# A change to a kernel

A Trainium2 kernel in raw Bass. Each change is traced through the code before it is run; then its result is given, and at the end why.

## The inputs

From the reference program:

~~~python
D_MODEL = 2048
BATCH = 1
SEQ = 256
DEPTH = 1
CHUNK = 64
EPS = 1e-5
SSD_EXPAND = 2
SSD_D_INNER = SSD_EXPAND * D_MODEL
SSD_HEAD_DIM = 64
SSD_HEADS = SSD_D_INNER // SSD_HEAD_DIM
SSD_GROUPS = 8
SSD_HEADS_PER_GROUP = SSD_HEADS // SSD_GROUPS
SSD_STATE = 128
SSD_CONV = 4
SSD_CONV_DIM = SSD_D_INNER + 2 * SSD_GROUPS * SSD_STATE
MLA_HEADS = 16
MLA_Q_RANK = 512
MLA_KV_RANK = 512
MLA_NOPE = 128
MLA_ROPE = 64
MLA_V = 128
MLA_QK = MLA_NOPE + MLA_ROPE
ROPE_THETA = 10000.0
Q_BLOCK = 128
N_BRANCH = 2
PEER_HEADS = 8
PEER_N_KEYS = 128
PEER_EXPERTS = PEER_N_KEYS * PEER_N_KEYS
PEER_TOPK = 16
PEER_D_KEY = 256
PEER_HALF = PEER_D_KEY // 2
PEER_TOKEN_BLOCK = 128
DEEPNORM_ALPHA = (2 * DEPTH) ** 0.25
DEEPNORM_BETA = (8 * DEPTH) ** -0.25
IN_WIDTHS = (SSD_D_INNER, SSD_CONV_DIM, SSD_HEADS, MLA_Q_RANK, MLA_KV_RANK, MLA_ROPE, N_BRANCH * D_MODEL)
IN_DIM = sum(IN_WIDTHS)
IN_OFFSETS = tuple(int(v) for v in np.cumsum(IN_WIDTHS)[:-1])
~~~

The reference program's inputs, by name, type and shape:

~~~text
x: float32 [1, 256, 2048]
c: float32 [1, 2048]
positions: int32 [1, 256]
w_ada: float32 [1, 2048, 12288]
b_ada: float32 [1, 12288]
w_in: float32 [1, 2048, 15488]
b_gate: float32 [1, 4096]
conv_w: float32 [1, 4, 6144]
conv_b: float32 [1, 6144]
dt_bias: float32 [1, 64]
A_log: float32 [1, 64]
D_skip: float32 [1, 64]
ssd_norm_w: float32 [1, 4096]
w_ssd_out: float32 [1, 4096, 2048]
q_norm_w: float32 [1, 512]
w_uq: float32 [1, 512, 3072]
kv_norm_w: float32 [1, 512]
w_ukv: float32 [1, 512, 4096]
w_mla_out: float32 [1, 2048, 2048]
w_mix_out: float32 [1, 2048, 2048]
ln1_g: float32 [1, 2048]
ln1_b: float32 [1, 2048]
peer_w_q: float32 [1, 2048, 2048]
peer_keys_1: float32 [1, 128, 128]
peer_keys_2: float32 [1, 128, 128]
peer_u: float32 [1, 16384, 2048]
peer_v: float32 [1, 16384, 2048]
ln2_g: float32 [1, 2048]
ln2_b: float32 [1, 2048]
~~~

## The kernel

This version passes the check below. Parts that the changes do not touch are left out, as marked.

~~~python
import math
from contextlib import ExitStack
import numpy as np
import concourse.bass as bass
from concourse import mybir
F32 = mybir.dt.float32
F32R = mybir.dt.float32r
U32 = mybir.dt.uint32
I32 = mybir.dt.int32
ALU = mybir.AluOpType
ACT = mybir.ActivationFunctionType
AX_X = mybir.AxisListType.X
ds = bass.ds
P = 128
D = 2048
SEQ = 256
BLK = SEQ // P
DC = D // P
# ... lines 19 to 32 left out
SCALE = (NOPE + ROPE) ** -0.5
W = 512
# ... lines 35 to 51 left out
PC_NW, PC_CB, PC_BG, PC_ADA = COLS_T1 + 96, COLS_T2, COLS_T2 + 48, COLS_T2 + 80
# ... lines 53 to 60 left out
U_WQ, N_WQ = 202, 8
# ... lines 62 to 78 left out
        self.eng, self.sem, self.n, self.trips = eng, sem, 0, 0
# ... lines 80 to 82 left out
    def wait(self, but=0):
        self.eng.wait_ge(self.sem, self.trips + self.n - but)
    def link(self, ins):
        self.step(ins)
        self.wait()
    def enter(self, i, per, first=0):
        self.trips, self.per, self.at = i * per - first * per, per, self.n
# ... lines 90 to 92 left out
def build(nc, a, out, stop="all"):
    ctx = ExitStack()
    with ctx:
        KB = 1024
        def at(name, offset, shape, dt=F32):
            return nc.alloc_sbuf_tensor_at(name, shape, dt, offset=SBUF_START + int(offset))
# ... lines 99 to 104 left out
        def sem(name):
            return ctx.enter_context(nc.semaphore(name))
# ... lines 107 to 120 left out
        st = sm("st", [P, 64])
        acc = sm("acc", [P, 2, W])
# ... lines 123 to 126 left out
        raw = at("raw", 14 * KB, [P, 4, 4, W])
        whi = at("whi", 46 * KB, [P, 2, 4, W], F32R)
        wlo = at("wlo", 62 * KB, [P, 2, 4, W], F32R)
        h_hi = at("h_hi", 78 * KB, [P, DC, SEQ], F32R)
        h_lo = at("h_lo", 94 * KB, [P, DC, SEQ], F32R)
        adabc = at("adabc", 78 * KB, [P, 4, D])
        gate1, shift2, scale2, gate2 = (adabc[:, j, :] for j in range(4))
        premix = at("premix", 110 * KB, [P, DC, SEQ])
        h2 = at("h2", 110 * KB, [P, BLK, D])
        x_in = at("x_in", 126 * KB, [P, BLK, D])
# ... lines 137 to 146 left out
        h2_hi = at("h2_hi", 126 * KB, [P, DC, SEQ], F32R)
        h2_lo = at("h2_lo", 142 * KB, [P, DC, SEQ], F32R)
        ada_in = at("ada_in", 174 * KB, [P, 4, 4, W])
        ada2_in = at("ada2_in", 190 * KB, [P, 4, 2, W])
        adarow = at("adarow", 206 * KB, [1, W])
# ... lines 152 to 179 left out
        x_tok = at("x_tok", 164 * KB, [P, BLK, W])
        xdt = at("xdt", 168 * KB, [P, BLK, W])
        xend = at("xend", 172 * KB, [P, W])
        zs = at("zs", 174 * KB, [P, BLK, W])
        yg = at("yg", 178 * KB, [P, BLK, W])
        rad = at("rad", 182 * KB, [P, 2, 4, P])
        mt = at("mt", 186 * KB, [P, BLK, HG, P])
        cbm = at("cbm", 194 * KB, [P, 3, P])
        yjunk = at("yjunk", 196 * KB, [P, W])
        g0 = at("g0", 192 * KB, [P, DC, SEQ])
        yT_hi = at("yT_hi", 158 * KB, [P, 2 * DC, SEQ], F32R)
        gtmp = at("gtmp", 190 * KB, [P, W])
# ... lines 192 to 197 stand in the diff
        rrow = at("rrow", 14 * KB, [P, ROWS, D])
        score = at("score", 78 * KB, [P, BLK * PEER_HEADS, 2 * KEYS])
        scur = at("scur", 94 * KB, [P, 2, KEYS])
        swork = at("swork", 95 * KB, [P, 2, KEYS])
        cand = at("cand", 96 * KB, [P, TOPK, TOPK])
        cwork = at("cwork", 97 * KB, [P, TOPK * TOPK])
# ... lines 204 to 221 left out
        fin = at("fin", 192 * KB, [P, D])
        ps = ctx.enter_context(nc.psum_tensor("ps", [P, 2, 2, W], F32))
        aux = ctx.enter_context(nc.psum_tensor("aux", [P, 4, W], F32))
        auxf = aux[:, :, :].rearrange("p b n -> p (b n)")
        psf = ps[:, :, :, :].rearrange("p a b n -> p (a b n)")
        raw_full = [sem(f"raw_full{j}") for j in range(4)]
        hi_ready = sem("hi_ready")
        lo_ready = sem("lo_ready")
# ... lines 230 to 243 left out
        ada_in_ready = sem("ada_in_ready")
# ... lines 245 to 315 left out
        res_in = sem("res_in")
        h2_ready = sem("h2_ready")
        h2_turned = sem("h2_turned")
        h2_hi_ready = sem("h2_hi_ready")
        h2_split = sem("h2_split")
# ... lines 321 to 324 left out
        score_v = sem("score_v")
        h2_psum = sem("h2_psum")
        ln2_in = sem("ln2_in")
        expert_ready = sem("expert_ready")
        top_ready = sem("top_ready")
        gate_exp = sem("gate_exp")
# ... lines 331 to 338 stand in the diff
        fin_ready = sem("fin_ready")
        out_done = sem("out_done")
        held = sem("held")
        dve_step = sem("dve_step")
        act_step = sem("act_step")
        pool_step = sem("pool_step")
# ... lines 345 to 351 left out
        ada_rows = nc.dram_tensor("ada_rows", (1, ADA_ALL * W), F32, kind="Internal").ap()
        order = ["setup", "low", "att", "mla", "ssd", "g0", "so", "mix", "h2", "wq", "all"]
# ... lines 354 to 356 left out
        last_unit = {"setup": U_LOW, "low": U_ATT, "att": U_MLA, "mla": U_SSD, "ssd": U_G0, "g0": U_SO,
                     "so": U_MIX, "mix": U_WQ, "h2": U_WQ, "wq": U_END, "all": U_END}[stop]
# ... lines 359 to 362 left out
        def _(sp_):
            def load(base, j, i, per, src):
# ... lines 365 to 367 left out
                kcs, width = src.shape[1:]
                dst = raw[:, n % 4, :, 0:width] if kcs == 4 else \
                    raw[:, n % 4].rearrange("p a b -> p (a b)")[:, 0:kcs * width].rearrange(
                        "p (kc n) -> p kc n", kc=kcs)
                sp_.dma_start(dst, src).then_inc(raw_full[n % 4], 16)
            def small_in(dst, src):
                sp_.dma_start(dst, src).then_inc(params_in, 16)
# ... lines 375 to 393 left out
            def ada1_unit(i, u):
                sp_.wait_ge(ada_used, i * 8 + (u + 1))
                sp_.sem_inc(held, 1)
                sp_.dma_start(ada_in[:, u % 4], w_ada[:, 4 * (u % 4):4 * (u % 4) + 4, ds(i * 2 * W + (u // 4) * W, W)])\
# ... lines 398 to 407 left out
            if on("low"):
                for s, col in enumerate((COL_QA, COL_KVA)):
                    for q in range(4):
                        load(U_LOW, 4 * s + q, 0, 0, w_in[:, 4 * q:4 * q + 4, col:col + W])
                for k, col in enumerate((COL_DT, COL_KR)):
                    load(U_LOW, 8 + k, 0, 0, w_in[:, :, col:col + 64])
            if on("att"):
                with sp_.Fori(0, 4) as i:
# ... lines 416 to 419 left out
                    for q in range(4):
                        load(U_ATT, 4 + q, i, N_ATT, w_in[:, 4 * q:4 * q + 4, ds(i * W + (COL_G + D), W)])
            if on("mla"):
                with sp_.Fori(0, 2) as i:
                    for u in range(8):
                        load(U_MLA, u, i, N_MLA, w_mo[:, 4 * (u % 4):4 * (u % 4) + 4, ds(i * 2 * W + (u // 4) * W, W)])
            if on("ssd"):
                with sp_.Fori(0, 4) as i:
                    for g in range(2):
                        for q in range(4):
                            load(U_SSD, 10 * g + q, i, N_SSD,
                                 w_in[:, 4 * q:4 * q + 4, ds(i * 2 * W + (COL_X + g * W), W)])
                        for k, col in enumerate((COL_B, COL_C)):
                            load(U_SSD, 10 * g + 4 + k, i, N_SSD, w_in[:, :, ds(i * 2 * P + (col + g * P), P)])
                        for q in range(4):
                            load(U_SSD, 10 * g + 6 + q, i, N_SSD,
                                 w_in[:, 4 * q:4 * q + 4, ds(i * 2 * W + (COL_Z + g * W), W)])
            if on("g0"):
                with sp_.Fori(0, 2) as i:
                    for u in range(8):
                        load(U_G0, u, i, N_G0,
                             w_in[:, 4 * (u % 4):4 * (u % 4) + 4, ds(i * 2 * W + COL_G + (u // 4) * W, W)])
            if on("so"):
                with sp_.Fori(0, 2) as i:
                    for u in range(16):
                        load(U_SO, u, i, N_SO,
                             w_so[:, 4 * (u % 8):4 * (u % 8) + 4, ds(i * 2 * W + (u // 8) * W, W)])
            if on("mix"):
                with sp_.Fori(0, 2) as i:
                    for u in range(8):
                        load(U_MIX, u, i, N_MIX, w_mix[:, 4 * (u % 4):4 * (u % 4) + 4, ds(i * 2 * W + (u // 4) * W, W)])
            if on("wq"):
                with sp_.Fori(0, 2) as i:
                    for u in range(8):
                        load(U_WQ, u, i, N_WQ, w_pq[:, 4 * (u % 4):4 * (u % 4) + 4, ds(i * 2 * W + (u // 4) * W, W)])
            if not on("wq"):
                for k in range(2):
                    load(last_unit, k, 0, 0, w_in[:, 0:4, 0:W])
# ... lines 458 to 463 left out
        def _(pe):
# ... lines 465 to 467 left out
            def token_unit(base, j, i, per, x_hi, x_lo, k0, klast, outs, width=W, kcs=4, used=True):
# ... lines 469 to 483 left out
            def channel_unit(base, j, i, per, x_hi, x_lo, k0, klast, tiles, kcs=4, used=True, width=P):
                wait_unit(base, j, i, per)
                n = (base + j) % 2
                hi, lo = whi[:, n], wlo[:, n]
                if kcs != 4:
                    hi, lo = (w.rearrange("p a b -> p (a b)")[:, 0:kcs * width].rearrange(
                        "p (kc n) -> p kc n", kc=kcs) for w in (hi, lo))
                for kc in range(kcs):
                    k = k0 + kc
                    for o, c, first in tiles:
                        wh, wl = hi[:, kc, c:c + width], lo[:, kc, c:c + width]
                        mm(o, wh, x_hi[:, k, :], start=(k == 0 and first), stop=False, skip_group_check=True)
                        mm(o, wh, x_lo[:, k, :], start=False, stop=False, skip_group_check=True)
                        last = mm(o, wl, x_hi[:, k, :], start=False, stop=(k == klast), skip_group_check=True)
                if used:
                    last.then_inc(pe_used, 1)
            def slab_tiles(buf):
                return [(ps[:, buf, t // 2, (t % 2) * SEQ:(t % 2) * SEQ + SEQ], t * P, t % 2 == 0) for t in range(4)]
# ... lines 502 to 564 left out
            if on("att"):
                pe.wait_ge(cn_split, 2)
                pe.wait_ge(kpe_read, 1)
                with pe.Fori(0, 4) as i:
# ... lines 569 to 608 left out
                    channel_unit(U_ATT, 4, i, N_ATT, h_hi, h_lo, 0, DC - 1, slab_tiles(0))
# ... lines 610 to 623 left out
                    channel_unit(U_ATT, 5, i, N_ATT, h_hi, h_lo, 4, DC - 1, slab_tiles(0))
                    channel_unit(U_ATT, 6, i, N_ATT, h_hi, h_lo, 8, DC - 1, slab_tiles(0))
# ... lines 626 to 630 left out
                    channel_unit(U_ATT, 7, i, N_ATT, h_hi, h_lo, 12, DC - 1, slab_tiles(0))
# ... lines 632 to 638 left out
                    sum_slab(ps[:, 1, 1, :], 0, i)
            if on("mla"):
# ... lines 641 to 644 left out
                with pe.Fori(0, 2) as i:
                    pe.wait_ge(row_ready, i * 2 + (ADA_MLA + 1))
                    for s in range(2):
                        for q in range(4):
                            pe.wait_ge(o_split, q + 1)
                            channel_unit(U_MLA, 4 * s + q, i, N_MLA, oT_hi, oT_lo, 4 * q, DC - 1, slab_tiles(1 - s))
# ... lines 651 to 653 left out
            if on("ssd"):
                def ssd_pair(i, first):
                    for g in range(2):
# ... lines 657 to 665 left out
                        for q in range(4):
                            channel_unit(U_SSD, u + q, i, N_SSD, h_hi, h_lo, 4 * q, DC - 1, slab_tiles(bx))
# ... lines 668 to 674 left out
                        for k in range(2):
                            channel_unit(U_SSD, u + 4 + k, i, N_SSD, h_hi, h_lo, 0, DC - 1,
                                         [(ps[:, bb, k, 0:SEQ], 0, True)], kcs=DC)
                        zout = [ps[:, bx, b, :] for b in range(BLK)]
# ... lines 679 to 703 left out
                def turn_y(number):
                    pe.wait_ge(ytok_ready, number)
# ... lines 706 to 714 left out
            if on("g0"):
                for s in range(4):
                    for q in range(4):
                        channel_unit(U_G0, 4 * s + q, 0, 0, h_hi, h_lo, 4 * q, DC - 1, slab_tiles(1 - s % 2))
                        if (s, q) == (0, 2):
                            turn_y(GROUPS)
            if on("so"):
                with pe.Fori(0, 2) as i:
                    for s in range(2):
                        for q in range(8):
                            pe.wait_ge(yt_split, q // 2 + 1)
                            channel_unit(U_SO, 8 * s + q, i, N_SO, yT_hi, yT_lo, 4 * q, 2 * DC - 1, slab_tiles(1 - s))
            if on("mix"):
                with pe.Fori(0, 2) as i:
                    for s in range(2):
                        for q in range(4):
                            pe.wait_ge(mx_split, q + 1)
                            token_unit(U_MIX, 4 * s + q, i, N_MIX, mx_hi, mx_lo, 4 * q, DC - 1,
                                       [ps[:, 1 - s, b, :] for b in range(BLK)])
            if on("h2"):
                for b in range(BLK):
# ... lines 736 to 744 stand in the diff
                    if s >= 2:
                        pe.wait_ge(score_a, s - 1)
                        pe.wait_ge(score_v, s - 1)
                    for b in range(BLK):
                        for t in range(4):
                            last = mm(aux[:, 2 * (s % 2) + b, t * KEYS:t * KEYS + KEYS],
                                      qT[:, 4 * s + t, b * P:b * P + P], keysT[:, t % 2, :], start=True, stop=True)
# ... lines 752 to 758 stand in the diff
        @block.scalar
        def _(act):
            F = nc.scalar.activation
            S = Steps(act, act_step)
            def hi(base, j, i, per, cols_=W):
                n = base + j
                act.wait_ge(raw_full[n % 4], full_count(base, j, i, per))
                act.wait_ge(pe_used, i * per + (n + 1))
                F(whi[:, n % 2, :, 0:cols_], raw[:, n % 4, :, 0:cols_], ACT.Copy).then_inc(hi_ready, 1)
            def hi_flat(base, j, i, per, count):
# ... lines 769 to 771 left out
                F(whi[:, n % 2].rearrange("p a b -> p (a b)")[:, 0:count],
                  raw[:, n % 4].rearrange("p a b -> p (a b)")[:, 0:count], ACT.Copy).then_inc(hi_ready, 1)
            def slab_done(base, j, i, per):
                act.wait_ge(pe_used, i * per + (base + j + 3))
            def root(dst, src, scale):
                F(dst, src, ACT.Sqrt, bias=con[:, C_EPS:C_EPS + 1], scale=scale).then_inc(std_ready, 1)
# ... lines 778 to 787 stand in the diff
            F(anegA[:, :], anegA[:, :], ACT.Exp).then_inc(neg_a, 1)
            for b in range(BLK):
                norm_root(b + 1)
            for r in range(4):
                act.wait_ge(x_turned, r + 1)
                F(xnT[:, 4 * r:4 * r + 4, :].rearrange("p k t -> p (k t)"),
                  auxf[:, 1024 * (r % 2):1024 * (r % 2) + 1024], ACT.Copy).then_inc(xT_ready, 1)
# ... lines 795 to 801 left out
            for q in range(4):
                act.wait_ge(h_full, q + 1)
                F(h_hi[:, 4 * q:4 * q + 4, :], xnT[:, 4 * q:4 * q + 4, :], ACT.Copy).then_inc(h_hi_ready, 1)
            if on("low"):
                def sumsq(s):
                    for b in range(BLK):
                        if s or b:
                            act.wait_ge(sumsq_ready, 2 * s + b)
                        F(junk[:, :], ps[:, s, b, :], ACT.Square, accum_out=st[:, 32 + 2 * s + b:33 + 2 * s + b])\
                            .then_inc(sumsq_ready, 1)
                    act.wait_ge(sumsq_ready, 2 * s + 2)
                    root(st[:, 36 + 2 * s:38 + 2 * s], st[:, 32 + 2 * s:34 + 2 * s], 1.0 / RANK)
                def split_cn(s, norm_col, dst):
                    act.wait_ge(cn_turned, s + 1)
                    for t in range(RC):
                        F(dst[:, t, :], auxf[:, 1024 * s + t * SEQ:1024 * s + (t + 1) * SEQ], ACT.Copy,
                          scale=cols[:, norm_col + t:norm_col + t + 1]).then_inc(cn_hi_ready, 1)
# ... lines 819 to 829 left out
                for k in range(2):
                    slab_done(U_LOW, 8 + k, 0, 0)
                    F(dk[:, k, :], ps[0:64, 0, k, 0:SEQ], ACT.Copy).then_inc(dk_copied, 1)
# ... lines 833 to 838 left out
                F(kpeT[:, :], aux[:, 3, 0:SEQ], ACT.Copy).then_inc(kpe_read, 1)
            act.sem_inc(row_stored, 16)
            def ada2_bias(slab):
                act.wait_ge(row_stored, slab * 16 + 16)
                nc.scalar.dma_start(adarow[:, :], a["b_ada"][:, ds(slab * W + ADA1 * W, W)]).then_inc(bias_in, 16)
            def ada2_store(slab):
                act.wait_ge(row_ready, slab + 2)
                nc.scalar.dma_start(ada_rows[:, ds(slab * W, W)], adarow[:, :]).then_inc(row_stored, 16)
            if on("att"):
                with act.Fori(0, 4) as i:
# ... lines 849 to 852 left out
                    F(qn[:, 0:2, :].rearrange("p h t -> p (h t)"), ps[:, 1, 0, :], ACT.Copy)
                    F(qr[:, :, :, :].rearrange("p b h n -> p (b h n)"), ps[:, 0, 0, :], ACT.Copy).then_inc(qr_copied, 1)
# ... lines 855 to 857 left out
                    F(kn[:, 0:2, :].rearrange("p h t -> p (h t)"), aux[:, 2, :], ACT.Copy)
                    F(vt[:, 0, :], aux[:, 0, :], ACT.Copy).then_inc(att_evac_a, 1)
                    act.wait_ge(qpe_turned, i + 1)
                    F(qpeT[:, :, :].rearrange("p h t -> p (h t)"), ps[:, 1, 0, :], ACT.Copy).then_inc(qpe_read, 1)
                    hi(U_ATT, 6, i, N_ATT)
                    act.wait_ge(negmax_ready, i + 1)
                    for h in range(4):
                        for b in range(BLK):
                            c = slice(b * P, P + b * 2 * P)
                            last = F(probs[:, h, c], aux[:, h, c], ACT.Exp, bias=st[:, 8 + 4 * b + h:9 + 4 * b + h],
                                     scale=SCALE, accum_out=st[:, 16 + 4 * b + h:17 + 4 * b + h])
# ... lines 869 to 871 left out
                    for h in (0, 2):
                        act.wait_ge(probs_turned, i * 4 + (h + 1))
                        F(pT[:, h, :], aux[:, h, 0:3 * P], ACT.Copy).then_inc(pT_a, 1)
                    hi(U_ATT, 9, i, N_ATT)
                    slab_done(U_ATT, 7, i, N_ATT)
                    for t in range(4):
                        last = F(premix[:, ds(i * 4 + t, 1), :].rearrange("p a t -> p (a t)"),
                                 ps[:, 0, t // 2, (t % 2) * SEQ:(t % 2) * SEQ + SEQ], ACT.Sigmoid,
                                 bias=cols[:, ds(i * 4 + (PC_BG + DC + t), 1)])
                    last.then_inc(b_free, 1)
                    act.wait_ge(pv_done, i + 1)
                    F(oT[:, ds(i * 4, 4), :], aux[:, :, 0:SEQ], ACT.Copy).then_inc(o_read, 1)
                    ada2_store(i)
            if on("mla"):
                act.wait_ge(o_read, 4)
                for q in range(4):
                    F(oT_hi[:, 4 * q:4 * q + 4, :], oT[:, 4 * q:4 * q + 4, :], ACT.Copy).then_inc(o_hi_ready, 1)
# ... lines 889 to 898 left out
            def store_y(number, tile):
                act.wait_ge(yt_turned, number)
                for t in range(4):
                    last = F(yT[:, ds(tile + t, 1), :].rearrange("p a t -> p (a t)"),
                             auxf[:, t * SEQ:(t + 1) * SEQ], ACT.Copy, scale=cols[:, ds(tile + (PC_NW + t), 1)])
                last.then_inc(yt_stored, 1)
            if on("ssd"):
                def ssd_pair(i, first):
                    for g in range(2):
# ... lines 908 to 933 left out
                        F(x_tok[:, :, :].rearrange("p b n -> p (b n)"), auxf[:, 0:1024], ACT.Copy).then_inc(xt_ready, 1)
# ... lines 935 to 937 left out
                        F(zs[:, :, :], ps[:, 1 - g, :, :], ACT.Silu).then_inc(z_silu, 1)
                        act.wait_ge(yg_ready, grp + 1)
                        for b in range(BLK):
                            if b:
                                act.wait_ge(ysq_ready, grp * 2 + 1)
                            last = F(yjunk[:, :], yg[:, b, :], ACT.Square, accum_out=st[:, 40 + b:41 + b])
                            last.then_inc(ysq_ready, 1)
                        act.wait_ge(ysq_ready, grp * 2 + 2)
                        root(st[:, 42:44], st[:, 40:42], 1.0 / W)
# ... lines 947 to 950 left out
            if on("g0"):
                for s in range(4):
# ... lines 953 to 957 left out
                    for t in range(4):
                        last = F(g0[:, 4 * s + t, :], ps[:, 1 - s % 2, t // 2, (t % 2) * SEQ:(t % 2) * SEQ + SEQ],
                                 ACT.Sigmoid, bias=cols[:, PC_BG + 4 * s + t:PC_BG + 4 * s + t + 1])
# ... lines 961 to 964 left out
                    F(yT_hi[:, 8 * s:8 * s + 8, :], yT[:, 8 * s:8 * s + 8, :], ACT.Copy).then_inc(yt_hi, 1)
# ... lines 966 to 969 left out
            if on("mix"):
                act.wait_ge(pe_used, U_MIX + 2)
                for q in range(4):
                    act.wait_ge(premix_ready, 2 * q + 2)
                    F(mx_hi[:, 4 * q:4 * q + 4, :], premix[:, 4 * q:4 * q + 4, :], ACT.Copy).then_inc(mx_hi_ready, 1)
                with act.Fori(0, 2) as i:
# ... lines 976 to 994 stand in the diff
                    F(score[:, 2 * s:2 * s + 2, :].rearrange("p h k -> p (h k)"), aux[:, 2 * (s % 2), :], ACT.Copy)\
                        .then_inc(score_a, 1)
                for s in range(4):
                    for q in range(4):
                        if U_WQ + 4 * s + q + 2 < U_END:
                            hi(U_WQ, 4 * s + q + 2, 0, 0)
# ... lines 1001 to 1007 stand in the diff
                act.wait_ge(score_v, 4)
                act.wait_ge(score_a, 4)
                for b in range(BLK):
                    if b:
                        act.wait_ge(row_used, ROWS + 2 * TOPK * PEER_HEADS * b)
                    F(auxf, h2[:, b, :], ACT.Copy).then_inc(h2_psum, 1)
                    def gate(n_expr, k):
                        act.wait_ge(top_ready, n_expr)
                        F(gex[:, k, :], tval[:, k, :], ACT.Exp, bias=ngm[:, k:k + 1], accum_out=gsum[:, k:k + 1])\
# ... lines 1017 to 1020 left out
                        for k in range(2):
                            act.wait_ge(row_used, i * (4 * TOPK) + (ROWS + (PEER_HEADS * b + k) * 2 * TOPK + TOPK))
                            F(gel[:, k, :], dots[:, k, :], ACT.Gelu).then_inc(gelu_ready, 1)
                            if not (last_one and k == 1):
                                gate(i * 2 + (PEER_HEADS * b + k + 2), 1 - k)
                    with act.Fori(0, 4 - b) as i:
# ... lines 1027 to 1033 stand in the diff
            S = Steps(dve, dve_step)
            link = S.link
            def lo(base, j, i, per, cols_=W):
                n = base + j
                dve.wait_ge(hi_ready, i * per + (n + 1))
                V.tensor_tensor(wlo[:, n % 2, :, 0:cols_], raw[:, n % 4, :, 0:cols_],
                                whi[:, n % 2, :, 0:cols_].bitcast(F32), ALU.subtract).then_inc(lo_ready, 1)
            def lo_flat(base, j, i, per, count):
# ... lines 1042 to 1044 left out
                V.tensor_tensor(flat(wlo[:, n % 2]), flat(raw[:, n % 4]), flat(whi[:, n % 2]).bitcast(F32),
                                ALU.subtract).then_inc(lo_ready, 1)
            def slab_done(base, j, i, per):
                dve.wait_ge(pe_used, i * per + (base + j + 3))
            def rsqrt(cols_, number):
                dve.wait_ge(std_ready, number)
                link(V.reciprocal(cols_, cols_))
            def stats(src, b=0):
                for k in range(4):
                    S.step(V.bn_stats(bn[:, b, k, :], src[:, k * W:(k + 1) * W]))
            def moments(b=0):
                S.wait()
                V.bn_aggr(st[:, 44 + 4 * b:46 + 4 * b], bn[:, b].rearrange("p a b -> p (a b)")).then_inc(var_ready, 1)
            def normalise(dst, src, number):
                stats(src)
# ... lines 1060 to 1069 stand in the diff
            dve.sem_inc(ada3_used, 2)
            dve.sem_inc(row_ready, 1)
            dve.sem_inc(row_used, ROWS)
            dve.wait_ge(rows_turned, 1)
            V.tensor_copy(cols[:, :], aux[:, 0, 0:COLS_ALL]).then_inc(cols_ready, 1)
            dve.wait_ge(rows_turned, 2)
            V.tensor_copy(keysT[:, :, :].rearrange("p a b -> p (a b)"), aux[:, 1, 0:2 * KEYS]).then_inc(cols_ready, 1)
            dve.wait_ge(c_ready, 1)
            def ada_rows_in(acc_, tile, k0, count, used=None):
                for kc in range(count):
# ... lines 1080 to 1082 left out
                    else:
                        last = V.scalar_tensor_tensor(acc_, tile[:, kc, :], csil[:, k:k + 1], acc_, ALU.mult, ALU.add)
# ... lines 1085 to 1108 left out
            for k in range(2):
                link(V.tensor_scalar(turn[:, :, :], ang[:, :, :], 1 / (2 * math.pi), 0.25 * k, ALU.mult, ALU.add))
                link(V.tensor_scalar(turn[:, :, :], turn[:, :, :], 12582912.0, None, ALU.add))
                link(V.tensor_scalar(turn[:, :, :], turn[:, :, :], 12582912.0, None, ALU.subtract))
                src = ang
                for c in (c1, c2, c3):
                    link(V.scalar_tensor_tensor(angs[:, k], turn[:, :, :], -c, src[:, :, :] if src is ang else src,
                                                ALU.mult, ALU.add))
                    src = angs[:, k]
                link(V.tensor_scalar(angs[:, k], angs[:, k], k * math.pi / 2, 3.1415925, ALU.add, ALU.min))
# ... lines 1119 to 1123 left out
            link(V.tensor_tensor(adacol[:, :], ps[:, 1, 1, 0:2 * DC], cols[:, PC_ADA:PC_ADA + 2 * DC], ALU.add))
            link(V.tensor_scalar(adacol[:, DC:2 * DC], adacol[:, DC:2 * DC], 1.0, None, ALU.add))
            dve.wait_ge(xT_ready, 4)
            def h_low_part(q):
                dve.wait_ge(h_hi_ready, q + 1)
                V.tensor_tensor(h_lo[:, 4 * q:4 * q + 4, :], xnT[:, 4 * q:4 * q + 4, :],
                                h_hi[:, 4 * q:4 * q + 4, :].bitcast(F32), ALU.subtract).then_inc(h_ready, 1)
            for q in range(4):
                for k in range(4 * q, 4 * q + 4):
                    last = V.tensor_scalar(xnT[:, k, :], xnT[:, k, :], adacol[:, DC + k:DC + k + 1],
                                           adacol[:, k:k + 1], ALU.mult, ALU.add)
# ... lines 1135 to 1155 left out
            def ada2_row(bank, slab):
                dve.wait_ge(bias_in, slab * 16 + 16)
                dve.wait_ge(acc_summed, slab + (ADA1 + 3))
                V.tensor_tensor(adarow[:, :], bank[0:1, :], adarow[:, :], ALU.add).then_inc(row_ready, 1)
            if on("low"):
                def rms(s):
                    rsqrt(st[:, 36 + 2 * s:38 + 2 * s], s + 3)
                    if s:
                        dve.wait_ge(cn_turned, s)
                    for b in range(BLK):
                        last = V.tensor_scalar(cn[:, b, :], ps[:, s, b, :], st[:, 36 + 2 * s + b:37 + 2 * s + b],
                                               None, ALU.mult)
                        S.step(last) if b == 0 else last.then_inc(cn_ready, 1)
                def split_cn(s, norm_col, dst_hi, dst_lo):
                    for t in range(RC):
                        dve.wait_ge(cn_hi_ready, RC * s + (t | 1) + 1)
                        last = V.scalar_tensor_tensor(
                            dst_lo[:, t, :], auxf[:, 1024 * s + t * SEQ:1024 * s + (t + 1) * SEQ],
                            cols[:, norm_col + t:norm_col + t + 1], dst_hi[:, t, :].bitcast(F32),
                            ALU.mult, ALU.subtract)
# ... lines 1176 to 1192 left out
                link(V.tensor_tensor(sp[0][:, :, :], aux[:, 0:2, 0:HEADS], bc, ALU.add))
# ... lines 1194 to 1220 left out
            if on("att"):
                cosb, sinb = (t[:, :, :].unsqueeze(2).broadcast_to([P, BLK, 4, ROPE]) for t in (cos2, sin2))
                with dve.Fori(0, 4) as i:
# ... lines 1224 to 1247 left out
                    V.tensor_scalar(st[:, 8:16], st[:, 0:8], -SCALE, None, ALU.mult).then_inc(negmax_ready, 1)
# ... lines 1249 to 1268 left out
            if on("mla"):
                for q in range(4):
                    dve.wait_ge(o_hi_ready, q + 1)
                    V.tensor_tensor(oT_lo[:, 4 * q:4 * q + 4, :], oT[:, 4 * q:4 * q + 4, :],
                                    oT_hi[:, 4 * q:4 * q + 4, :].bitcast(F32), ALU.subtract).then_inc(o_split, 1)
                dve.wait_ge(b_free, 5)
                with dve.Fori(0, 2) as i:
                    S.enter(i, 4 + 2 * (DC - 1))
                    for s in range(2):
# ... lines 1278 to 1282 left out
                        for k in range(2):
                            m = premix[:, ds(i * 8 + (4 * s + 2 * k), 2), :]
                            S.step(V.tensor_tensor(m, ps[:, 1 - s, k, :].rearrange("p (k t) -> p k t", t=SEQ), m,
# ... lines 1286 to 1288 left out
            if on("ssd"):
                SSD_STEPS = 25 + DC - 1
                def ssd_pair(i, first):
                    for g in range(2):
# ... lines 1293 to 1301 left out
                        def conv(tiles):
                            for dst, src, tile in tiles:
                                S.step(V.tensor_scalar(dst, src, cols[:, ds(tile + PC_CW[3], 1)],
                                                       cols[:, ds(tile + PC_CB, 1)], ALU.mult, ALU.add))
                            for j in (2, 1, 0):
                                s = 3 - j
                                for t, (dst, src, tile) in enumerate(tiles):
                                    S.wait(len(tiles) - 1 - (t if j == 0 else 0))
                                    last = V.scalar_tensor_tensor(dst[:, s:SEQ], src[:, 0:SEQ - s],
                                                                  cols[:, ds(tile + PC_CW[j], 1)], dst[:, s:SEQ],
                                                                  ALU.mult, ALU.add)
                                    S.step(last) if j else last.then_inc(conv_done, 1)
                        slab_done(U_SSD, u + 3, i, N_SSD)
                        conv([(xc[:, t, :], ps[:, 1 - g, t // 2, (t % 2) * SEQ:(t % 2) * SEQ + SEQ],
# ... lines 1316 to 1318 left out
                        conv([(bcT[:, 0, :], ps[:, g, 0, 0:SEQ], i * 2 + (32 + g))])
                        lo(U_SSD, u + 7, i, N_SSD)
                        slab_done(U_SSD, u + 5, i, N_SSD)
                        conv([(bcT[:, 1, :], ps[:, g, 1, 0:SEQ], i * 2 + (40 + g))])
# ... lines 1323 to 1345 left out
                        link(V.tensor_tensor(y1, y1, aux[:, 1, :], ALU.add))
                        S.step(V.tensor_tensor(y1, y1, x_tok[:, 1, :], ALU.add))
                        S.step(V.tensor_tensor(yg[:, 0, :], aux[:, 0, :], x_tok[:, 0, :], ALU.add))
# ... lines 1349 to 1352 left out
                        rsqrt(st[:, 42:44], grp + 5)
                        for b in range(BLK):
                            last = V.tensor_scalar(yg[:, b, :], yg[:, b, :], st[:, 42 + b:43 + b], None, ALU.mult)
# ... lines 1356 to 1363 left out
            if on("g0"):
                for s in range(4):
# ... lines 1366 to 1369 left out
                    V.tensor_tensor(yT_lo[:, y8, :], yT[:, y8, :], yT_hi[:, y8, :].bitcast(F32), ALU.subtract)\
                        .then_inc(yt_split, 1)
            if on("so"):
                dve.wait_ge(g0_ready, 4)
                with dve.Fori(0, 2) as i:
                    S.enter(i, 4)
                    for s in range(2):
# ... lines 1377 to 1379 left out
                        for k in range(2):
                            m = ds(i * 8 + (4 * s + 2 * k), 2)
                            gt = gtmp[:, :].rearrange("p (k t) -> p k t", t=SEQ)
                            link(V.tensor_tensor(gt, ps[:, 1 - s, k, :].rearrange("p (k t) -> p k t", t=SEQ),
                                                 g0[:, m, :], ALU.mult))
                            V.tensor_tensor(premix[:, m, :], premix[:, m, :], gt, ALU.add).then_inc(premix_ready, 1)
                            dve.wait_ge(premix_ready, i * 4 + (2 * s + k + 1))
                S.leave(2)
            if on("mix"):
                for q in range(4):
                    dve.wait_ge(mx_hi_ready, q + 1)
                    V.tensor_tensor(mx_lo[:, 4 * q:4 * q + 4, :], premix[:, 4 * q:4 * q + 4, :],
                                    mx_hi[:, 4 * q:4 * q + 4, :].bitcast(F32), ALU.subtract).then_inc(mx_split, 1)
                dve.wait_ge(res_in, 16 * 4)
                dve.wait_ge(ada_in_ready, 16 * 4)
                with dve.Fori(0, 2) as i:
                    S.enter(i, 12)
                    for s in range(2):
# ... lines 1398 to 1400 left out
                        c = ds(i * 2 * W + s * W, W)
                        for b in range(BLK):
                            link(V.scalar_tensor_tensor(mtmp[:, :], gate1[:, c], 1.0, ps[:, 1 - s, b, :],
                                                        ALU.add, ALU.mult))
                            link(V.scalar_tensor_tensor(x1[:, b, c], x1[:, b, c], ALPHA, mtmp[:, :],
                                                        ALU.mult, ALU.add))
                            S.step(V.bn_stats(bn[:, b, ds(i * 2 + s, 1), :].rearrange("p a n -> p (a n)"),
# ... lines 1408 to 1437 stand in the diff
                def top16(vals, idx, src, work):
                    dve.sem_inc(held, 1)
                    link(V.max(vals[:, 0:8], src))
                    dve.sem_inc(held, 1)
                    link(V.max_index(idx[:, 0:8], vals[:, 0:8], src))
                    dve.sem_inc(held, 1)
                    link(V.match_replace(work, vals[:, 0:8], src, NEG))
# ... lines 1445 to 1453 left out
                def top_pairs(k):
                    link(V.tensor_copy(sidf[:, :, :], sidx[:, :, :]))
                    link(V.tensor_tensor(cand[:, :, :], sval[:, 0, :].unsqueeze(2).broadcast_to([P, TOPK, TOPK]),
                                         sval[:, 1, :].unsqueeze(1).broadcast_to([P, TOPK, TOPK]), ALU.add))
                    top16(tval[:, k, :], tpos, cand[:, :, :].rearrange("p a b -> p (a b)"), cwork[:, :])
                def top_experts(k):
# ... lines 1460 to 1462 left out
                    for s in range(2):
# ... lines 1464 to 1467 left out
                        link(V.tensor_reduce(tsel[:, s, :], onehot[:, :, :], AX_X, ALU.add))
                    link(V.scalar_tensor_tensor(eidf[:, :], tsel[:, 0, :], float(KEYS), tsel[:, 1, :], ALU.mult, ALU.add))
# ... lines 1470 to 1480 left out
                for s in range(4):
                    for q in range(4):
                        if U_WQ + 4 * s + q + 2 < U_END:
                            lo(U_WQ, 4 * s + q + 2, 0, 0)
                        if s and q == 2:
                            score_out(s - 1)
                        if (s, q) == (2, 0):
                            dve.wait_ge(score_a, 1)
                            top_sides(0)
                        if (s, q) == (2, 2):
                            top_pairs(0)
# ... lines 1492 to 1498 stand in the diff
                dve.wait_ge(ln2_in, 32)
                dve.wait_ge(qT_a, 4)
                for b in range(BLK):
                    link(V.memset(psf, 0.0))
                    dve.wait_ge(h2_psum, b + 1)
                    dve.wait_ge(score_a, 4)
                    base = b * PEER_HEADS * 2 * TOPK
                    def pair(i, last_one, i_sem):
                        for k in range(2):
                            r0 = base + k * 2 * TOPK
                            for e in range(TOPK):
                                row = use_row(r0, e, i_sem)
                                last = V.tensor_tensor_reduce(row, row, auxf, 1.0, 0.0, ALU.mult, ALU.add,
# ... lines 1512 to 1518 left out
                            link(V.reciprocal(st[:, 48 + k:49 + k], gsum[:, k:k + 1]))
                            dve.wait_ge(gelu_ready, i_sem * 2 + (PEER_HEADS * b + k + 1))
                            link(V.scalar_tensor_tensor(wgt[:, k, :], gel[:, k, :], st[:, 48 + k:49 + k],
                                                        gex[:, k, :], ALU.mult, ALU.mult))
                            for e in range(TOPK):
# ... lines 1524 to 1526 left out
                                V.scalar_tensor_tensor(psf, row, wgt[:, k, e:e + 1], psf, ALU.mult, ALU.add)\
# ... lines 1528 to 1537 left out
                    link(V.scalar_tensor_tensor(fin[:, :], gate2, 1.0, psf, ALU.add, ALU.mult))
                    link(V.scalar_tensor_tensor(fin[:, :], x1[:, b, :], ALPHA, fin[:, :], ALU.mult, ALU.add))
                    link(normalise(fin[:, :], fin[:, :], 17 + b))
                    link(V.tensor_tensor(fin[:, :], fin[:, :], ln2[:, 0, :], ALU.mult))
                    V.tensor_tensor(fin[:, :], fin[:, :], ln2[:, 1, :], ALU.add).then_inc(fin_ready, 1)
        @block.gpsimd
        def _(pool):
            G = nc.gpsimd
            S = Steps(pool, pool_step)
            def ada2(slab, q, in_ssd=False):
                for e in range(2):
# ... lines 1549 to 1553 left out
                    G.dma_start(ada2_in[:, 2 + e if in_ssd else j % 4],
                                w_ada[:, 2 * j:2 * j + 2, ds(slab * W + ADA1 * W, W)])\
# ... lines 1556 to 1561 left out
            if on("ssd"):
# ... lines 1563 to 1566 left out
                with pool.Fori(0, 4) as i:
                    S.enter(i, 4)
                    for g in range(2):
# ... lines 1570 to 1572 left out
                        for k in range(4):
# ... lines 1574 to 1576 left out
                            G.tensor_tensor(rad[:, k % 2, :, :], upper.unsqueeze(1).broadcast_to([P, 4, P]),
# ... lines 1578 to 1583 left out
                        for b in range(BLK):
                            S.step(G.tensor_tensor(v3(xdt[:, b, :]), v3(x_tok[:, b, :]),
                                                   per_head(dtv[:, b, ds(hd, HG)]), ALU.mult))
                        S.wait()
                        G.tensor_tensor(v3(xend[:, :]), v3(xdt[:, 0, :]), per_head(toend[:, ds(hd, HG)]), ALU.mult)\
                            .then_inc(xdt_ready, 1)
                        for b in range(BLK):
                            last = G.tensor_tensor(v3(x_tok[:, b, :]), v3(x_tok[:, b, :]),
# ... lines 1592 to 1596 left out
            if on("mix"):
                pool.wait_ge(pe_used, U_SO + 2)
                pool.wait_ge(row_stored, 16 * (ADA_ALL + 1))
                for k in range(4):
                    G.dma_start(adabc[:, k, :], ada_rows[:, k * D:(k + 1) * D].broadcast_to([P, D]))\
                        .then_inc(ada_in_ready, 16)
                pool.wait_ge(premix_ready, 8)
                for b in range(BLK):
                    G.dma_start(x1[:, b, :], a["x"][0, b * P:(b + 1) * P, :]).then_inc(res_in, 16)
# ... lines 1606 to 1616 stand in the diff
                    G.dma_start(ln2[:, k, :], a[n].broadcast_to([P, D])).then_inc(ln2_in, 16)
                for b in range(BLK):
                    base = b * PEER_HEADS * 2 * TOPK
                    def pair(i):
                        for k in range(2):
                            pool.wait_ge(expert_ready, i * 2 + (PEER_HEADS * b + k + 1))
                            for s, table in enumerate(("peer_u", "peer_v")):
                                for e in range(TOPK):
# ... lines 1625 to 1631 left out
                                    G.indirect_dma_start(
# ... lines 1633 to 1641 left out
def kernel(**inputs):
# ... lines 1643 to 1650 left out
    out = nc.dram_tensor("out", (1, SEQ, D), F32, kind="ExternalOutput").ap()
# ... lines 1652 to 1654 left out
~~~

## The check

Each version is built for the chip and then run in the instruction-level simulator with its race detector on. The run must end, and the outputs must be finite and agree with the reference within bounds. A version can fail by a data race, a semaphore race, a deadlock, NaN or inf, wrong values, a read of memory that it has not written, or a refusal by the build. The simulator fills memory that was never written with NaN and refuses most reads of bytes that still belong to an earlier tile. The race detector takes semaphore waits and drains, with what follows from them, as order. Queue order serves between TensorE's matmuls and transposes, except in the row-tile case below; on another engine it does not order a compute instruction's write after an earlier compute instruction's read, whatever the distance. It also counts as data races, when nothing orders them, two engines on one PSUM bank and 32-partition quadrant, reads included; two matmuls from different row tiles of one tiling mode into one bank and quadrant; and two Pool instructions in which different Q7 cores both read or both write the same 16 partitions, the cores being counted from each operand's start partition. A wait on an engine's compute instruction covers its earlier compute instructions. Most reads of SBUF or PSUM bytes last written under another tensor's name are refused, padding included.

## Change 1, to the kernel above

~~~diff
--- before.py
+++ after.py
@@ -192,6 +192,7 @@
         x1 = at("x1", 158 * KB, [P, BLK, D])
         ln1 = at("ln1", 174 * KB, [P, 2, D])
         mtmp = at("mtmp", 190 * KB, [P, W])
+        ln2_junk = at("ln2_junk", 126 * KB, [P, D])
         qT = at("qT", 192 * KB, [P, DC, SEQ])
         ln2 = at("ln2", 174 * KB, [P, 2, D])
         ROWS = 8
@@ -331,8 +332,8 @@
         gelu_ready = sem("gelu_ready")
         row_full = [sem(f"row_full{j}") for j in range(ROWS)]
         row_used = sem("row_used")
-        offset_ready = sem("offset_ready")
-        normed = sem("normed")
+        scale_plus = sem("scale_plus")
+        ln2_step = sem("ln2_step")
         x1_ready = sem("x1_ready")
         var_ready = sem("var_ready")
         std_ready = sem("std_ready")
@@ -736,9 +737,9 @@
                     pe.wait_ge(h2_ready, b + 1)
                     for t in range(DC):
                         last = nc.tensor.transpose((auxf, psf)[b][:, t * P:t * P + P], h2[:, b, t * P:t * P + P], ident)
-                    last.then_inc(h2_turned, 1)
+                        if t % 4 == 3:
+                            last.then_inc(h2_turned, 1)
             if on("wq"):
-                pe.wait_ge(h2_split, BLK)
                 def scores(s):
                     pe.wait_ge(qT_a, s + 1)
                     pe.wait_ge(qT_v, s + 1)
@@ -752,7 +753,9 @@
                     last.then_inc(score_done, 1)
                 for s in range(4):
                     for q in range(4):
-                        channel_unit(U_WQ, 4 * s + q, 0, 0, h2_hi, h2_lo, 4 * q, DC - 1, slab_tiles(1 - s % 2))
+                        if s == 0:
+                            pe.wait_ge(h2_split, BLK * max(2, q + 1))
+                        channel_unit(U_WQ, 4 * s + q, 0, 0, h2_hi, h2_lo, 4 * q, DC - 1, slab_tiles(s % 2))
                         if s and q == 1:
                             scores(s - 1)
                 scores(3)
@@ -778,10 +781,6 @@
             def norm_root(number, b=0):
                 act.wait_ge(var_ready, number)
                 root(st[:, 46 + 4 * b:47 + 4 * b], st[:, 45 + 4 * b:46 + 4 * b], 1.0)
-            def apply_norm(dst, src, b, number):
-                act.wait_ge(offset_ready, number)
-                F(dst, src, ACT.Identity, bias=st[:, 47 + 4 * b:48 + 4 * b], scale=st[:, 46 + 4 * b:47 + 4 * b])\
-                    .then_inc(normed, 1)
             act.wait_ge(cols_ready, 1)
             F(csil[:, :], cols[:, PC_C:PC_C + DC], ACT.Silu).then_inc(c_ready, 1)
             act.wait_ge(params_in, 16 * 18)
@@ -976,19 +975,24 @@
                     for u in range(8):
                         hi(U_MIX, u + 2, i, N_MIX)
             if on("h2"):
-                for n in range(2 * BLK):
-                    if n < 2:
-                        norm_root(n + 3, n)
-                    if n == 1:
-                        for b in range(BLK):
-                            apply_norm(x1[:, b, :], x1[:, b, :], b, b + 1)
-                    if n >= 2:
-                        norm_root(n + 3, n - 2)
-                        apply_norm(h2[:, n - 2, :], x1[:, n - 2, :], n - 2, n + 1)
                 for b in range(BLK):
-                    act.wait_ge(h2_turned, b + 1)
-                    F(h2_hi[:, :, b * P:b * P + P], (auxf, psf)[b].rearrange("p (k t) -> p k t", t=P), ACT.Copy)\
-                        .then_inc(h2_hi_ready, 1)
+                    norm_root(b + 3, b)
+                for b in range(BLK):
+                    act.wait_ge(x1_ready, b + 1)
+                    total, minus_mean, square = (st[:, 52 + 3 * b + j:53 + 3 * b + j] for j in range(3))
+                    F(ln2_junk[:, :], x1[:, b, :], ACT.Copy, accum_out=total).then_inc(ln2_step, 1)
+                    act.wait_ge(ln2_step, 3 * b + 1)
+                    F(minus_mean, total, ACT.Copy, scale=-1.0 / D).then_inc(ln2_step, 1)
+                    act.wait_ge(ln2_step, 3 * b + 2)
+                    F(ln2_junk[:, :], x1[:, b, :], ACT.Square, bias=minus_mean, accum_out=square).then_inc(ln2_step, 1)
+                    act.wait_ge(ln2_step, 3 * b + 3)
+                    root(st[:, 46 + 4 * b:47 + 4 * b], square, 1.0 / D)
+                for b in range(BLK):
+                    for q in range(4):
+                        act.wait_ge(h2_turned, 4 * b + q + 1)
+                        F(h2_hi[:, 4 * q:4 * q + 4, b * P:b * P + P],
+                          (auxf, psf)[b][:, q * W:q * W + W].rearrange("p (k t) -> p k t", t=P), ACT.Copy)\
+                            .then_inc(h2_hi_ready, 1)
             if on("wq"):
                 def score_out(s):
                     act.wait_ge(score_done, s + 1)
@@ -1001,7 +1005,7 @@
                         if s and q == 2:
                             score_out(s - 1)
                     slab_done(U_WQ, 4 * s + 3, 0, 0)
-                    F(qT[:, 4 * s:4 * s + 2, :].rearrange("p k t -> p (k t)"), ps[:, 1 - s % 2, 0, :], ACT.Copy)\
+                    F(qT[:, 4 * s:4 * s + 2, :].rearrange("p k t -> p (k t)"), ps[:, s % 2, 0, :], ACT.Copy)\
                         .then_inc(qT_a, 1)
                 score_out(3)
             if on("all"):
@@ -1027,7 +1031,7 @@
                         pair(i, False)
                     if b:
                         pair(3, True)
-                    norm_root(b + 7)
+                    norm_root(b + 5)
         @block.vector
         def _(dve):
             V = nc.vector
@@ -1060,10 +1064,6 @@
                 moments()
                 rsqrt(st[:, 46:47], number)
                 return V.tensor_scalar(dst, src, st[:, 44:45], st[:, 46:47], ALU.subtract, ALU.mult)
-            def offset(b, number):
-                rsqrt(st[:, 46 + 4 * b:47 + 4 * b], number)
-                V.scalar_tensor_tensor(st[:, 47 + 4 * b:48 + 4 * b], st[:, 44 + 4 * b:45 + 4 * b], -1.0,
-                                       st[:, 46 + 4 * b:47 + 4 * b], ALU.mult, ALU.mult).then_inc(offset_ready, 1)
             dve.sem_inc(lo_ready, 4)
             dve.sem_inc(ada_used, 4)
             dve.sem_inc(ada2_used, 4)
@@ -1408,30 +1408,29 @@
                                               x1[:, b, c]))
                 S.leave(2)
             if on("h2"):
+                dve.wait_ge(res_in, 16 * 4)
+                dve.wait_ge(scale_plus, 1)
                 for b in range(BLK):
                     moments(b)
                 for b in range(BLK):
-                    offset(b, 13 + b)
-                dve.wait_ge(normed, 1)
-                link(V.tensor_tensor(x1[:, 0, :], x1[:, 0, :], ln1[:, 0, :], ALU.mult))
-                link(V.tensor_tensor(x1[:, 0, :], x1[:, 0, :], ln1[:, 1, :], ALU.add))
-                stats(x1[:, 0, :], 0)
-                moments(0)
-                offset(0, 15)
-                def modulate(b):
-                    dve.wait_ge(normed, 3 + b)
-                    link(V.scalar_tensor_tensor(h2[:, b, :], scale2, 1.0, h2[:, b, :], ALU.add, ALU.mult))
-                    V.tensor_tensor(h2[:, b, :], h2[:, b, :], shift2, ALU.add).then_inc(h2_ready, 1)
-                modulate(0)
-                dve.wait_ge(x1_ready, 2)
-                stats(x1[:, 1, :], 1)
-                moments(1)
-                offset(1, 16)
-                modulate(1)
+                    rsqrt(st[:, 46 + 4 * b:47 + 4 * b], 13 + b)
+                    link(V.scalar_tensor_tensor(x1[:, b, :], x1[:, b, :], st[:, 44 + 4 * b:45 + 4 * b], ln1[:, 0, :],
+                                                ALU.subtract, ALU.mult))
+                    V.scalar_tensor_tensor(x1[:, b, :], x1[:, b, :], st[:, 46 + 4 * b:47 + 4 * b], ln1[:, 1, :],
+                                           ALU.mult, ALU.add).then_inc(x1_ready, 1)
                 for b in range(BLK):
-                    dve.wait_ge(h2_hi_ready, b + 1)
-                    V.tensor_tensor(h2_lo[:, :, b * P:b * P + P], (auxf, psf)[b].rearrange("p (k t) -> p k t", t=P),
-                                    h2_hi[:, :, b * P:b * P + P].bitcast(F32), ALU.subtract).then_inc(h2_split, 1)
+                    rsqrt(st[:, 46 + 4 * b:47 + 4 * b], 15 + b)
+                    link(V.scalar_tensor_tensor(h2[:, b, :], x1[:, b, :], st[:, 53 + 3 * b:54 + 3 * b], scale2,
+                                                ALU.add, ALU.mult))
+                    V.scalar_tensor_tensor(h2[:, b, :], h2[:, b, :], st[:, 46 + 4 * b:47 + 4 * b], shift2,
+                                           ALU.mult, ALU.add).then_inc(h2_ready, 1)
+                for q in range(4):
+                    for b in range(BLK):
+                        dve.wait_ge(h2_hi_ready, 4 * b + q + 1)
+                        V.tensor_tensor(h2_lo[:, 4 * q:4 * q + 4, b * P:b * P + P],
+                                        (auxf, psf)[b][:, q * W:q * W + W].rearrange("p (k t) -> p k t", t=P),
+                                        h2_hi[:, 4 * q:4 * q + 4, b * P:b * P + P].bitcast(F32), ALU.subtract)\
+                            .then_inc(h2_split, 1)
             if on("wq"):
                 NEG = -3.0e38
                 iota = con[:, C_IOTA:C_IOTA + TOPK]
@@ -1492,7 +1491,7 @@
                         if (s, q) == (3, 0):
                             top_experts(0)
                     slab_done(U_WQ, 4 * s + 3, 0, 0)
-                    V.tensor_copy(qT[:, 4 * s + 2:4 * s + 4, :].rearrange("p k t -> p (k t)"), ps[:, 1 - s % 2, 1, :])\
+                    V.tensor_copy(qT[:, 4 * s + 2:4 * s + 4, :].rearrange("p k t -> p (k t)"), ps[:, s % 2, 1, :])\
                         .then_inc(qT_v, 1)
                 score_out(3)
             if on("all"):
@@ -1606,11 +1605,8 @@
                 for k, n in enumerate(("ln1_g", "ln1_b")):
                     G.dma_start(ln1[:, k, :], a[n].broadcast_to([P, D])).then_inc(res_in, 16)
             if on("h2"):
-                pool.wait_ge(res_in, 16 * 4)
-                pool.wait_ge(normed, 2)
-                G.tensor_tensor(x1[:, 1, :], x1[:, 1, :], ln1[:, 0, :], ALU.mult).then_inc(x1_ready, 1)
-                pool.wait_ge(x1_ready, 1)
-                G.tensor_tensor(x1[:, 1, :], x1[:, 1, :], ln1[:, 1, :], ALU.add).then_inc(x1_ready, 1)
+                pool.wait_ge(ada_in_ready, 16 * 4)
+                G.tensor_scalar(scale2, scale2, 1.0, None, ALU.add).then_inc(scale_plus, 1)
             if on("all"):
                 pool.wait_ge(h2_ready, BLK)
                 for k, n in enumerate(("ln2_g", "ln2_b")):
~~~

### Trace

1. The diff in order.
 - New `ln2_junk` at 126 KB, [P, 2048] fp32, 8 KiB (126 to 134).
 - Semaphores `offset_ready` and `normed` go; `scale_plus` and `ln2_step` come.
 - PE: `h2_turned` now rises every four transposes. The `h2_split` wait moves into slab 0, and slabs go to `slab_tiles(s % 2)`.
 - ACT: `apply_norm` goes. LayerNorm 2 sums use `st` columns 52 to 57. `h2_hi` is written by quarters. The qT copy reads `ps[:, s % 2, 0]`. The final `norm_root(b + 5)`.
 - DVE: `offset` goes. x1 and h2 use fused instructions, `h2_lo` goes by quarters, and qT reads `ps[:, s % 2, 1]`.
 - Pool: the two x1 instructions become one in-place add on `scale2`.

2. `ln2_junk` shares 126 to 134 KB with `h2_hi`, and perhaps with the left-out `mx_hi`. Can its first write meet a PE read from the mix phase? ACT waits `x1_ready` 1. DVE raises that after the mix loop, whose arithmetic uses all the slabs; the slab waits themselves are in left-out lines that the diff does not touch. `moments` waits on the steps after them. The mix matmuls are therefore behind the write.
 Later, `h2_hi` overwrites these bytes. That write waits `h2_turned`, which needs `h2_ready`, which needs `std_ready` 15 or later, and that root follows `act.wait_ge(ln2_step, 3 * b + 3)`. For b=1 the first `h2_hi` write could come before b=1's Square only if ACT left program order; with `h2_turned` 1 it still follows the printed wait `ln2_step` 6 on its own queue. Nothing reads `ln2_junk`, and every `h2_hi` byte is rewritten under its own name before PE reads it.

3. ACT's chain by numbers, b=0: Copy with sum into column 52, `ln2_step` 1; wait 1; column 53 = -total/2048, `ln2_step` 2; wait 2; Square with bias column 53, sum into 54, `ln2_step` 3; wait 3; root into column 46. For b=1: columns 55, 56, 57, steps 4, 5, 6, and column 50. The waits 3b+1, 3b+2 and 3b+3 match, and each junk rewrite is behind a wait on the previous one.
 Are the operands legal? All are SBUF fp32. The Trainium skill's ScalarE table page says bias, scale and accumulator output work the same whichever table is read; it lists special operand handling for Copy, but no ban on its accumulator. A [P,1] bias on Square is ordinary. The passing code already gives accumulators to Square and Exp without zeroing their columns first, in `sumsq` and the attention loop, so the sum is an overwrite.
 `st` has 64 columns, so 57 fits. Columns 44 to 51 hold moments, roots and later reciprocals; 52 to 57 meet no printed user. Left-out lines could use them, which cannot be settled here.

4. Counts of `var_ready` and `std_ready`. Setup makes `var_ready` 2. The h2 phase now raises it only by `moments(0)` and `moments(1)`, to 3 and 4; ACT waits `b + 3`. The final `normalise` raises it to 5 and 6; ACT waits `b + 5`. `std_ready` still takes four roots here: 13, 14 for x1 and 15, 16 for h2, then `17 + b` as before. Only ACT raises it, in order.

5. DVE x1 phase. `rsqrt` waits 13, inverts column 46 with a link. Then x1 = (x1 - mean) * ln1 gain, linked, and x1 = x1 * rstd + ln1 offset, raising `x1_ready`. The algebra is LayerNorm. Column 44 comes from `bn_aggr`, covered through `var_ready` and `std_ready`. `ln1` has landed: `dve.wait_ge(res_in, 16 * 4)` counts two x1 DMAs and two ln1 DMAs at their full total.
 Can ACT's second root overwrite column 46 while DVE still reads it? That root comes after ACT's wait `x1_ready` b+1, raised by the last reader of that column. It closes. The b=1 row uses column 50 in the same way.

6. DVE h2 phase. `rsqrt(…, 15 + b)` covers column 53 or 56 too, because ACT waited for `minus_mean` before Square and for Square before the root. h2 = (x1 + minus_mean) * scale2 after scale2 has become 1 + scale2; then h2 * rstd + shift2. That equals the old form. x1 is only read by ACT meanwhile.
 h2 covers the bytes of `premix`. ACT's premix reads were met through `mx_hi_ready`; DVE's own reads for `mx_lo` precede many step waits that cover earlier instructions. The write is ordered.

7. Pool: `pool.wait_ge(ada_in_ready, 16 * 4)` covers the four adabc DMAs, then scale2 is changed in place under the name `adabc`. DVE in mix reads gate1 (78 to 86 KB), while scale2 is 94 to 102 KB, so no overlap. DVE reads scale2 only after `scale_plus` 1. Later `scur`, `swork`, `cand` and `cwork` overwrite scale2 from DVE, after its linked read. No printed line adds another 1 to scale2. `tensor_scalar` on SBUF touches no PSUM. The removed `x1_ready` pair and `normed` waits leave no printed waiter behind. `ln2` overwrites `ln1` after `h2_ready` 2, which follows DVE's only ln1 reads.

8. PE transposes. `(auxf, psf)[b]` has 2048 columns; transposes 4q to 4q+3 fill exactly bank q of aux (b=0) or ps (b=1). `h2_turned` reaches 8; ACT waits `4 * b + q + 1`, giving 1 to 8. PE may write bank q+1 while ACT reads bank q: separate banks, which the Trainium skill's PSUM page allows. ACT's target `h2_hi[:, 4q:4q+4, b*P:b*P+P]` matches the columns of quarter q.
 DVE waits `4 * b + q + 1` in the order (q0,b0)=1, (q0,b1)=5, (q1,b0)=2, (q1,b1)=6, up to (q3,b1)=8. Each covers ACT's read of that same bank, so no ACT and DVE pair meets on a bank.

9. The early start of WQ is the tightest place. Slab 0 now writes `ps[:, 0]`, which are psf banks 0 and 1, holding b=1 quarters 0 and 1. PE waits `h2_split` at BLK * max(2, q+1): 4, 4, 6, 8. Four increments mean quarters 0 and 1 for both blocks, so DVE's reads of psf banks 0 and 1 are finished; ACT's are finished too, since DVE waited 5 and 6. Does unit q=0 clear something still needed? `start` clears only its own bank, and quarters 2 and 3 lie in `ps[:, 1]`. Unit 0 reads k 0 to 3, unit 1 k 4 to 7, both split at 4; unit 2 has k 8 to 11 at 6; unit 3 has k 12 to 15 at 8.
 Had slab 0 stayed in `ps[:, 1]`, the wait of 4 would not suffice; the swap of buffers is what makes it hold.

10. Later slabs. Slab 1 writes `ps[:, 1]` after the wait of 8. `scores(0)` at s=1, q=1 writes aux, also after 8, and waits `qT_a` 1 and `qT_v` 1. Thus slab 2 returning to `ps[:, 0]` follows both qT copies of slab 0. `scores(1)` in slab 2 protects slab 3 in the same way. ACT and DVE both use `s % 2`, matching PE. In `all`, the memset of psf follows `qT_a` 4, and DVE's own copy is covered through `score_done`, since `scores(3)` waited `qT_v` 4.

11. Is there a cycle? ACT finishes two roots, then waits x1; for x1 DVE needs those roots, and `res_in` and `scale_plus` from Pool. DVE then waits roots 15 and 16, which need only `x1_ready`. PE needs h2, ACT needs `h2_turned`, DVE needs `h2_hi_ready`. WQ units 0 and 1 were prepared in mix (`u + 2`), and unit 2 follows the h2 work on ACT and DVE, which does not wait for WQ matmuls. No cycle appears.

12. No fault was found. The riskiest new access is PE's slab 0 write into `ps[:, 0]` while ACT and DVE may still read the transposed h2; `pe.wait_ge(h2_split, BLK * max(2, q + 1))` with `slab_tiles(s % 2)` closes it. What remains open is an unseen user of `st` columns 52 to 57 and the builder's view of Copy with an accumulator. The forecast is a pass.

Verdict before the run: it passes the check (chance of passing: 88 in 100).

### Result

The version passed the check.

## Why change 1 passed

A near version failed with a data race:

~~~text
PsumBankConflict: PSUM bank conflict (core 0): PE WRITE(ps) and the earlier Activation READ(ps) both use PSUM bank 2, partitions 0-31, and nothing orders them: the earlier instruction is Activation instruction #541 and engine PE is only synchronized with Activation instructions through #539.
Prior Instruction I-8241 : ACT Activation wait:S[h2_turned]>=7 out=[dt.float32r@h2_hi_84_set+2176:[[4096, 128], [256, 4], [1, 128]]] in=[dt.float32@ps_set+1024:[[2048, 128], [1, 512]], 0, 1, 0] func=ActivationFunctionType.Copy  update:S[h2_hi_ready]++1
[cut]
~~~

From that version to this one:

~~~diff
--- before.py
+++ after.py
@@ -755,6 +755,6 @@
                     for q in range(4):
                         if s == 0:
-                            pe.wait_ge(h2_split, BLK * (q + 1))
-                        channel_unit(U_WQ, 4 * s + q, 0, 0, h2_hi, h2_lo, 4 * q, DC - 1, slab_tiles(1 - s % 2))
+                            pe.wait_ge(h2_split, BLK * max(2, q + 1))
+                        channel_unit(U_WQ, 4 * s + q, 0, 0, h2_hi, h2_lo, 4 * q, DC - 1, slab_tiles(s % 2))
                         if s and q == 1:
                             scores(s - 1)
@@ -1006,5 +1006,5 @@
                             score_out(s - 1)
                     slab_done(U_WQ, 4 * s + 3, 0, 0)
-                    F(qT[:, 4 * s:4 * s + 2, :].rearrange("p k t -> p (k t)"), ps[:, 1 - s % 2, 0, :], ACT.Copy)\
+                    F(qT[:, 4 * s:4 * s + 2, :].rearrange("p k t -> p (k t)"), ps[:, s % 2, 0, :], ACT.Copy)\
                         .then_inc(qT_a, 1)
                 score_out(3)
@@ -1492,5 +1492,5 @@
                             top_experts(0)
                     slab_done(U_WQ, 4 * s + 3, 0, 0)
-                    V.tensor_copy(qT[:, 4 * s + 2:4 * s + 4, :].rearrange("p k t -> p (k t)"), ps[:, 1 - s % 2, 1, :])\
+                    V.tensor_copy(qT[:, 4 * s + 2:4 * s + 4, :].rearrange("p k t -> p (k t)"), ps[:, s % 2, 1, :])\
                         .then_inc(qT_v, 1)
                 score_out(3)
~~~

The tightest place is the first WQ unit, which now starts before all of the transposed h2 has left PSUM. `slab_tiles` makes every unit write both banks of one `ps` buffer. For b=1, those banks hold quarters that ACT copies to `h2_hi` and DVE subtracts into `h2_lo`.

Here slab 0 goes to `slab_tiles(s % 2)`, that is `ps[:, 0]`, holding quarters 0 and 1. `pe.wait_ge(h2_split, BLK * max(2, q + 1))` starts it at 4. DVE's fourth increment follows its wait for `h2_hi_ready` 6, so both engines have finished with both banks. `ps[:, 1]` is first written in slab 1, after the wait of 8.

The near version waited only `BLK * (q + 1)`, 2 for q=0, and wrote `ps[:, 1]`. DVE's second increment covers `h2_hi_ready` 5, which is ACT through b=1, q=0. The message matches: PE is synchronized through Activation #539, while #541 waits `h2_turned` 7 (b=1, q=2) and reads `ps_set+1024`, bank 2.

The deciding rule is in the message: PE and ACT on one bank and partition quadrant must be ordered. The Trainium skill's PSUM page says the same of the chip.

The trace in hindsight. The forecast was right. Step 9 decided it: it recounts as waits 4, 4, 6, 8, with banks 0 and 1 free at 4. Its remark that a wait of 4 would not suffice with slab 0 in `ps[:, 1]` agrees with the near run, whose first wait was even lower, 2.

The pass settles for the simulator the doubts left in step 12: the accumulator on Copy builds, and no unseen user of `st` columns 52 to 57 spoils a result. Step 2 (slab waits, `mx_hi`) and step 10 (DVE's wait on `score_done`) rested partly on left-out lines.

To carry over. When matmuls are let start on a partial count while other engines still drain transposes from PSUM, check the count against every bank the first unit writes, as well as against the operand slices it reads.
